# Seven-product block scheme for part of the gate/up projection, with a flat x layout and reworked latent-query evacuation

A Trainium2 kernel in Tile, reviewed for correctness before it was run.

## The reference

~~~python
import jax, jax.numpy as jnp
from jax import lax
import numpy as np
D_MODEL = 2048
BATCH = 1
SEQ = 256
DEPTH = 1
CHUNK = 64
QUERY_BLOCK = 128
SB_HEADS = 8
SB_HEAD_DIM = 128
MLA_HEADS = 8
MLA_NOPE_DIM = 128
MLA_ROPE_DIM = 64
MLA_V_DIM = 128
MLA_Q_RANK = 768
MLA_KV_RANK = 512
N_BRANCHES = 2
D_FF = -(-8 * D_MODEL // (3 * 256)) * 256
ROPE_THETA = 10000.0
NORM_EPS = 1e-6
NEG_INF = -1e30
SB_WIDTH = SB_HEADS * SB_HEAD_DIM
MLA_QK_DIM = MLA_NOPE_DIM + MLA_ROPE_DIM
IN_WIDTHS = [SB_WIDTH, SB_WIDTH, SB_WIDTH, MLA_Q_RANK, MLA_KV_RANK, MLA_ROPE_DIM, N_BRANCHES * D_MODEL]
D_IN = int(sum(IN_WIDTHS))
IN_OFFSETS = [int(o) for o in np.cumsum(IN_WIDTHS)[:-1]]
kernel_name = "sandwich_gated_stickbreaking_mla_swiglu"
def rms_norm(x, g):
    xf = x.astype(jnp.float32)
    y = xf * lax.rsqrt(jnp.mean(xf * xf, axis=-1, keepdims=True) + NORM_EPS)
    return (y * g.astype(jnp.float32)).astype(x.dtype)
def rope(x, positions):
    half = MLA_ROPE_DIM // 2
    inv_freq = ROPE_THETA ** (-jnp.arange(half, dtype=jnp.float32) / half)
    ang = positions.astype(jnp.float32)[..., None] * inv_freq
    if x.ndim == 4:
        ang = ang[:, :, None, :]
    cos, sin = jnp.cos(ang), jnp.sin(ang)
    xf = x.astype(jnp.float32)
    x1, x2 = xf[..., :half], xf[..., half:]
    return jnp.concatenate([x1 * cos - x2 * sin, x2 * cos + x1 * sin], axis=-1).astype(x.dtype)
def to_blocks(t):
    b, s = t.shape[:2]
    return jnp.moveaxis(t.reshape(b, s // QUERY_BLOCK, QUERY_BLOCK, *t.shape[2:]), 1, 0)
def from_blocks(t):
    t = jnp.moveaxis(t, 0, 1)
    return t.reshape(t.shape[0], -1, *t.shape[3:])
def stick_breaking_attention(q, k, v):
    seq = k.shape[1]
    scale = SB_HEAD_DIM ** -0.5
    key_pos = jnp.arange(seq)
    def one_block(args):
        qb, blk = args
        z = jnp.einsum('bqhd,bkhd->bhqk', qb, k).astype(jnp.float32) * scale
        q_pos = blk * QUERY_BLOCK + jnp.arange(QUERY_BLOCK)
        valid = key_pos[None, :] < q_pos[:, None]
        log_keep = jnp.where(valid, jax.nn.log_sigmoid(-z), 0.0)
        log_suffix = lax.cumsum(log_keep, axis=3, reverse=True) - log_keep
        w = jnp.where(valid, jnp.exp(jax.nn.log_sigmoid(z) + log_suffix), 0.0)
        return jnp.einsum('bhqk,bkhd->bqhd', w.astype(v.dtype), v)
    n_blocks = q.shape[1] // QUERY_BLOCK
    return from_blocks(lax.map(one_block, (to_blocks(q), jnp.arange(n_blocks))))
def mla_attention(q_nope, q_rope, k_nope, k_rope, v):
    seq = k_nope.shape[1]
    scale = MLA_QK_DIM ** -0.5
    key_chunk = jnp.arange(seq) // CHUNK
    def one_block(args):
        qn, qr, blk = args
        s = (jnp.einsum('bqhd,bkhd->bhqk', qn, k_nope)
             + jnp.einsum('bqhr,bkr->bhqk', qr, k_rope)).astype(jnp.float32) * scale
        q_chunk = (blk * QUERY_BLOCK + jnp.arange(QUERY_BLOCK)) // CHUNK
        allowed = key_chunk[None, :] <= q_chunk[:, None]
        p = jax.nn.softmax(jnp.where(allowed, s, NEG_INF), axis=-1)
        return jnp.einsum('bhqk,bkhd->bqhd', p.astype(v.dtype), v)
    n_blocks = q_nope.shape[1] // QUERY_BLOCK
    out = lax.map(one_block, (to_blocks(q_nope), to_blocks(q_rope), jnp.arange(n_blocks)))
    return from_blocks(out)
def setup_inputs(seed: int = 0) -> dict:
    key = jax.random.key(seed)
    ks = jax.random.split(key, 20)
    f32 = jnp.float32
    def w(k, shape, fan_in):
        return jax.random.normal(k, shape, f32) * fan_in ** -0.5
    def gain(k, dim):
        return 1.0 + 0.1 * jax.random.normal(k, (DEPTH, dim), f32)
    x = jax.random.normal(ks[0], (BATCH, SEQ, D_MODEL), f32)
    offsets = jax.random.randint(ks[1], (BATCH, 1), 0, 4096) * CHUNK
    positions = (offsets + jnp.arange(SEQ, dtype=jnp.int32)[None, :]).astype(jnp.int32)
    return {
        "x": x,
        "positions": positions,
        "norm_pre_mix": gain(ks[2], D_MODEL),
        "w_in": w(ks[3], (DEPTH, D_MODEL, D_IN), D_MODEL),
        "b_gate": 0.1 * jax.random.normal(ks[4], (DEPTH, N_BRANCHES * D_MODEL), f32),
        "q_norm": gain(ks[5], MLA_Q_RANK),
        "w_uq": w(ks[6], (DEPTH, MLA_Q_RANK, MLA_HEADS * MLA_QK_DIM), MLA_Q_RANK),
        "kv_norm": gain(ks[7], MLA_KV_RANK),
        "w_ukv": w(ks[8], (DEPTH, MLA_KV_RANK, MLA_HEADS * (MLA_NOPE_DIM + MLA_V_DIM)), MLA_KV_RANK),
        "w_o_sb": w(ks[9], (DEPTH, SB_WIDTH, D_MODEL), SB_WIDTH),
        "w_o_mla": w(ks[10], (DEPTH, MLA_HEADS * MLA_V_DIM, D_MODEL), MLA_HEADS * MLA_V_DIM),
        "w_out": w(ks[11], (DEPTH, D_MODEL, D_MODEL), D_MODEL),
        "norm_post_mix": gain(ks[12], D_MODEL),
        "norm_pre_ffn": gain(ks[13], D_MODEL),
        "w_gate_up": w(ks[14], (DEPTH, D_MODEL, 2 * D_FF), D_MODEL),
        "w_down": w(ks[15], (DEPTH, D_FF, D_MODEL), D_FF),
        "norm_post_ffn": gain(ks[16], D_MODEL),
    }
def reference(x, positions, norm_pre_mix, w_in, b_gate, q_norm, w_uq, kv_norm, w_ukv,
              w_o_sb, w_o_mla, w_out, norm_post_mix, norm_pre_ffn, w_gate_up, w_down,
              norm_post_ffn):
    b, s, _ = x.shape
    h = x
    for l in range(DEPTH):
        u = rms_norm(h, norm_pre_mix[l])
        proj = u @ w_in[l]
        q_sb, k_sb, v_sb, q_lat, kv_lat, k_r, gate_logits = jnp.split(proj, IN_OFFSETS, axis=-1)
        q_sb = q_sb.reshape(b, s, SB_HEADS, SB_HEAD_DIM)
        k_sb = k_sb.reshape(b, s, SB_HEADS, SB_HEAD_DIM)
        v_sb = v_sb.reshape(b, s, SB_HEADS, SB_HEAD_DIM)
        y_sb = stick_breaking_attention(q_sb, k_sb, v_sb).reshape(b, s, SB_WIDTH) @ w_o_sb[l]
        q = (rms_norm(q_lat, q_norm[l]) @ w_uq[l]).reshape(b, s, MLA_HEADS, MLA_QK_DIM)
        q_nope, q_rope = q[..., :MLA_NOPE_DIM], rope(q[..., MLA_NOPE_DIM:], positions)
        kv = (rms_norm(kv_lat, kv_norm[l]) @ w_ukv[l]).reshape(b, s, MLA_HEADS, MLA_NOPE_DIM + MLA_V_DIM)
        k_nope, v_mla = kv[..., :MLA_NOPE_DIM], kv[..., MLA_NOPE_DIM:]
        k_rope = rope(k_r, positions)
        y_mla = mla_attention(q_nope, q_rope, k_nope, k_rope, v_mla).reshape(b, s, MLA_HEADS * MLA_V_DIM) @ w_o_mla[l]
        gates = jax.nn.sigmoid((gate_logits + b_gate[l]).astype(jnp.float32)).astype(h.dtype)
        g_sb, g_mla = gates[..., :D_MODEL], gates[..., D_MODEL:]
        mixed = (g_sb * y_sb + g_mla * y_mla) @ w_out[l]
        h = h + rms_norm(mixed, norm_post_mix[l])
        gu = rms_norm(h, norm_pre_ffn[l]) @ w_gate_up[l]
        g, up = gu[..., :D_FF], gu[..., D_FF:]
        h = h + rms_norm((jax.nn.silu(g) * up) @ w_down[l], norm_post_ffn[l])
    return h
_drawn_inputs = setup_inputs
def setup_inputs(seed=0):
    import zlib
    import numpy as np
    out = dict(_drawn_inputs(seed))
    spreads = {}
    factors = {'q_norm': 3.112}
    for name, (base, spread) in spreads.items():
        noise = np.random.default_rng([zlib.crc32(name.encode()), seed]).standard_normal(out[name].shape)
        drawn = base * np.exp(spread * noise) if base else spread * noise
        out[name] = __import__('jax').numpy.asarray(drawn.astype(out[name].dtype))
    for name, factor in factors.items():
        out[name] = (out[name] * factor).astype(out[name].dtype)
    return out
~~~

## The kernel before

This version passed the check below.

Parts that the change does not touch are left out, as marked.

~~~python
import math
from contextlib import ExitStack
import numpy as np
import concourse.bass as bass
import concourse.tile as tile
from concourse import mybir
from concourse.masks import make_identity
from concourse._compat import with_exitstack
F32 = mybir.dt.float32
F32R = mybir.dt.float32r
I32 = mybir.dt.int32
AF = mybir.ActivationFunctionType
ALU = mybir.AluOpType
AX = mybir.AxisListType
P = 128
D = 2048
T = 256
NH = 8
KD = D // P
FF = 5632
KF = FF // P
EPS = 1e-6
COLS = (("norm_pre_mix", KD), ("q_norm", 6), ("kv_norm", 4), ("norm_pre_ffn", KD), ("inv_freq", 1))
NEG = -1e30
MAGIC = 1.5 * 2.0 ** 23
LIM = 0.49999997
LATE = 4
AHEAD = 4
HEAD0 = 6
WARM = 7
HEAD = 2
TAIL = 2
SB_SCALE = 128 ** -0.5
MLA_SCALE = 192 ** -0.5
TWO_PI = 2.0 * math.pi
INV_2PI_BITS = 0x28BE60DB9391054A7F09D5F47D4D377036D8A5664F10E4107F9458EAF7AEF1586DC91B8E909374B8
INV_2PI_LEN = 320
def inv_two_pi_chunks(n):
    out, pos = [], 2
    for j in range(n):
        chunk = (INV_2PI_BITS >> (INV_2PI_LEN - pos - 12)) & 0xFFF
        out.append(float(chunk) * 2.0 ** -(pos + 12))
        pos += 12
    return out
@with_exitstack
def block_kernel(ctx: ExitStack, tc: tile.TileContext, a: dict, out: bass.AP):
    nc = tc.nc
    V, S, G, TE = nc.vector, nc.scalar, nc.gpsimd, nc.tensor
    const = ctx.enter_context(tc.tile_pool(name="const", bufs=1))
    big = ctx.enter_context(tc.tile_pool(name="big", bufs=1))
    wp = ctx.enter_context(tc.tile_pool(name="wp", bufs=3))
    sl = ctx.enter_context(tc.tile_pool(name="sl", bufs=52))
    tmp = ctx.enter_context(tc.tile_pool(name="tmp", bufs=2))
    pmm = ctx.enter_context(tc.tile_pool(name="pmm", bufs=2, space=bass.MemoryType.PSUM))
    pat = ctx.enter_context(tc.tile_pool(name="pat", bufs=4, space=bass.MemoryType.PSUM))
    def slot(name, dt=F32):
        return sl.tile([P, 2, T], dt, tag="slot", name=name)
    def at_bank(name):
        return pat.tile([P, 512], F32, tag="at", name=name)
    def mm_pair(name):
        return pmm.tile([P, 2, 512], F32, tag="mm", name=name)
    packed = const.tile([P, sum(n for _, n in COLS)], F32, tag="packed", name="packed")
# ... lines 63 to 69 left out
    ones = const.tile([P, P], F32, tag="ones", name="ones")
    V.memset(ones, 1.0)
    streams, split_ins = {}, [None, None]
    def unit(stream, cols_n, ends=None, loads=None):
        off = streams.get(stream, 0)
        streams[stream] = off + P * cols_n
        src = a[stream][off:off + P * cols_n].rearrange("(p c) -> p c", p=P)
        raw = wp.tile([P, 1024], F32, tag="raw", name=f"raw_{stream}_{off}", bufs=4)
        hi = wp.tile([P, 1024], F32R, tag="hi", name=f"hi_{stream}_{off}", bufs=4)
        lo = wp.tile([P, 1024], F32R, tag="lo", name=f"lo_{stream}_{off}", bufs=4)
        at = 0
        for end in loads or (cols_n,):
            nc.sync.dma_start(raw[:, at:end], src[:, at:end])
            at = end
        at = 0
        for end in ends or (cols_n,):
            cs = slice(at, end)
            split_ins[0] = S.activation(hi[:, cs], raw[:, cs], AF.Copy)
            split_ins[1] = V.tensor_tensor(lo[:, cs], raw[:, cs], hi[:, cs].bitcast(F32), op=ALU.subtract)
            at = end
        return hi, lo
    xs = big.tile([P, KD, 2, T], F32R, tag="A", name="xs")
    xT = [None] * 8
    def load_x(queue, k, n):
        if k % 2 == 0:
            xT[k // 2] = slot(f"xT{k // 2}")
        return queue.dma_start(xT[k // 2][:, k % 2:k % 2 + n], a["xT"][:, k:k + n, :]).ins
    def split_x(k):
        x_t = xT[k // 2][:, k % 2]
        S.activation(xs[:, k, 0], x_t, AF.Copy, scale=gpre[:, k:k + 1])
        return V.scalar_tensor_tensor(xs[:, k, 1], x_t, gpre[:, k:k + 1], xs[:, k, 0].bitcast(F32),
                                      op0=ALU.mult, op1=ALU.subtract).ins
    def rsqrt(r, v):
        t = slot("newton").rearrange("p a b -> p (a b)")[:, :r.free_size()]
        S.activation(r, v, AF.Sqrt)
        V.reciprocal(r, r)
        V.tensor_tensor(t, r, r, op=ALU.mult)
        V.tensor_tensor(t, t, v, op=ALU.mult)
        V.tensor_scalar(t, t, -0.5, 1.5, op0=ALU.mult, op1=ALU.add)
        V.tensor_tensor(r, r, t, op=ALU.mult)
    def col_sums(acc, name):
        ps = at_bank(f"{name}_col")
        for t in range(2):
            TE.matmul(ps[:, t:t + 1], lhsT=acc[:, t * P:(t + 1) * P], rhs=ones[:, 0:1], start=t == 0, stop=True,
                      skip_group_check=True)
        return ps[:, 0:2]
    def spread(col, name, u, *rows):
        b = const.tile([P, 2, P], F32, tag="spread", name=f"{name}_b", bufs=2)
        for t in range(2):
            V.tensor_scalar_mul(b[:, t], ones, col[:, t:t + 1])
        def rest():
            ps = at_bank(f"{name}_row")
            for t in range(2):
                TE.matmul(ps[:, t * P:t * P + P], lhsT=b[:, t], rhs=ident, start=t == 0, stop=True,
                          skip_group_check=True)
            for row, factor in rows:
                S.activation(row, ps[:, :T], AF.Copy, scale=factor)
        at_unit(u, rest)
    hooks, count = {}, [0]
    def at_unit(u, *fns):
        hooks.setdefault(u, []).extend(fns)
    def unit_done(mm):
        u = count[0]
        count[0] += 1
        with tc.issue_after(mm.ins), tc.issue_after(split_ins[0].ins), tc.issue_after(split_ins[1].ins):
            for fn in hooks.pop(u, ()):
                fn()
    def pair(name, stream, K, per, rhs):
        ps = mm_pair(f"{name}_ps")
        for u in range(K // per):
            hi, lo = unit(stream, per * 2 * P)
            for i in range(per):
                k = u * per + i
                for j in range(2):
                    o = (i * 2 + j) * P
                    r = rhs(k)
                    TE.matmul(ps[:, j, :], lhsT=hi[:, o:o + P], rhs=r, start=k == 0, stop=False,
                              skip_group_check=True)
                    mm = TE.matmul(ps[:, j, 0:T], lhsT=lo[:, o:o + P], rhs=r[:, 0], start=False, stop=k == K - 1,
                                   skip_group_check=True)
            unit_done(mm)
        return ps
    def fold(ps, row, out_t):
        tb = tmp.tile([P, 2, T], F32, tag="t2", name="tb", bufs=6)
        S.activation(tb, ps[:, :, T:], AF.Copy)
        V.tensor_tensor(out_t, ps[:, :, 0:T], tb, op=ALU.add)
        if row is not None:
            V.tensor_tensor(out_t, out_t, row[:, None, :].to_broadcast([P, 2, T]), op=ALU.mult)
    def token(name, stream, K, lhs, done=None):
        if done:
            ps = [mm_pair(f"{name}_ps{t}")[:, 0] for t in range(2)]
        else:
            both = mm_pair(f"{name}_ps")
            ps = [both[:, t] for t in range(2)]
        n = K // 2
        late = LATE if done else 0
        order = [(u, t) for u in range(n - late) for t in range(2)]
        order += [(u, t) for t in range(2) for u in range(n - late, n)]
        w = {}
        for u, t in order:
            if u not in w:
                w[u] = unit(stream, 1024)
            hi, lo = w[u]
            ts = slice(t * P, t * P + P)
            for i in range(2):
                k = u * 2 + i
                l = lhs(k)
                cs = slice(i * 512, i * 512 + 512)
                TE.matmul(ps[t], lhsT=l[0][:, ts], rhs=hi[:, cs], start=k == 0, stop=False)
                TE.matmul(ps[t], lhsT=l[1][:, ts], rhs=hi[:, cs], start=False, stop=False)
# ... lines 180 to 187 left out
    r0 = const.tile([P, T], F32, tag="r", name="r0")
    r0c = const.tile([P, 2], F32, tag="r0c", name="r0c")
# ... lines 190 to 192 left out
    r0c_sq = const.tile([P, 2], F32, tag="r0c_sq", name="r0c_sq")
    acc_x = []
    def x_stats():
        ssx = slot("ssx")
        for c in range(8):
            sq = ssx if c == 0 else tmp.tile([P, 2, T], F32, tag="t2", name=f"sq{c}", bufs=6)
# ... lines 199 to 205 left out
    def x_scale():
        vc = const.tile([P, 2], F32, tag="vxc", name="vxc")
# ... lines 208 to 211 left out
    ident = const.tile([P, P], F32, tag="ident", name="ident")
    negones = const.tile([P, P], F32, tag="negones", name="negones")
    negT = const.tile([P, P], F32, tag="negT", name="negT")
    negT_r = const.tile([P, P], F32R, tag="negT_r", name="negT_r")
    negones_r = const.tile([P, P], F32R, tag="negones_r", name="negones_r")
    perm = const.tile([P, P], F32, tag="perm", name="perm")
    both = const.tile([P, P], F32, tag="both", name="both")
    both_sw = const.tile([P, P], F32, tag="both_sw", name="both_sw")
    mask = const.tile([P, 384], F32, tag="mask", name="mask")
    sgn = const.tile([P, 1], F32, tag="sgn", name="sgn")
    def constants():
        make_identity(nc, ident)
        for b in range(4):
            o = b ^ 1
            G.tensor_copy(perm[:, b * 32:b * 32 + 32], ident[:, o * 32:o * 32 + 32])
            G.tensor_tensor(both[:, b * 32:b * 32 + 32], ident[:, b * 32:b * 32 + 32],
                            ident[:, (b ^ 2) * 32:(b ^ 2) * 32 + 32], op=ALU.add)
            G.tensor_tensor(both_sw[:, b * 32:b * 32 + 32], ident[:, o * 32:o * 32 + 32],
                            ident[:, (o ^ 2) * 32:(o ^ 2) * 32 + 32], op=ALU.add)
            G.memset(sgn[b * 32:b * 32 + 32], -1.0 if b % 2 == 0 else 1.0)
        G.memset(negones, -1.0)
        G.affine_select(negT, negones, pattern=[[-1, P]], compare_op=ALU.is_ge, fill=0.0, base=0,
# ... lines 234 to 239 left out
    def angles():
        posi = slot("posi", I32)[:, 0]
        S.dma_start(posi, a["positions"].partition_broadcast(P))
        ang, a1, a2 = slot("ang")[:, 0], slot("a1")[:, 0], slot("a2")[:, 0]
        turn, pr, pf = slot("turn")[:, 0], slot("pr")[:, 0], slot("pf")[:, 0]
        V.tensor_copy(ang, posi)
        V.tensor_scalar_mul(ang, ang, cols["inv_freq"])
        V.tensor_scalar_mul(a1, ang, 4097.0)
        V.tensor_tensor(a2, a1, ang, op=ALU.subtract)
        V.tensor_tensor(a1, a1, a2, op=ALU.subtract)
        V.tensor_tensor(a2, ang, a1, op=ALU.subtract)
        def wrap(t):
            V.tensor_scalar(pf, t, MAGIC, -MAGIC, op0=ALU.add, op1=ALU.add)
            V.tensor_tensor(t, t, pf, op=ALU.subtract)
        yield
        c = inv_two_pi_chunks(5)
        V.tensor_scalar_mul(turn, a1, c[0])
        V.tensor_copy(posi, turn)
        V.tensor_copy(pf, posi)
        V.tensor_tensor(turn, turn, pf, op=ALU.subtract)
        for part, j in ((a1, 1), (a2, 0), (a1, 2), (a2, 1)):
            V.tensor_scalar_mul(pr, part, c[j])
            wrap(pr)
            V.tensor_tensor(turn, turn, pr, op=ALU.add)
            wrap(turn)
            yield
        for part, j in ((a1, 3), (a2, 2), (a1, 4), (a2, 3)):
            V.tensor_scalar_mul(pr, part, c[j])
            V.tensor_tensor(turn, turn, pr, op=ALU.add)
        yield
        V.tensor_scalar_add(cost, turn, 0.25)
        for t in (turn, cost):
            wrap(t)
            V.tensor_scalar(t, t, LIM, -LIM, op0=ALU.min, op1=ALU.max)
        yield
        S.activation(sint, turn, AF.Sin, scale=TWO_PI)
        S.activation(cost, cost, AF.Sin, scale=TWO_PI)
        V.tensor_scalar_mul(sint, sint, sgn)
    trig_steps = angles()
    stat_steps = x_stats()
    for u in [*range(2, 17, 2), 17]:
        at_unit(u, lambda: next(stat_steps, None))
    at_unit(8, constants)
    at_unit(22, x_scale)
    for u in (17, 19, 21, 24, 26, 28, 30, 32, 33, 36):
        at_unit(u, lambda: next(trig_steps, None))
    lat = {}
    def first_products():
        both = [mm_pair(f"lat_q{p}_ps") for p in range(2)]
        ps = [[b[:, j] for j in range(2)] for b in both] + [[at_bank(f"lat_q2{j}_ps") for j in range(2)]]
        order = [(k, p) for k in range(KD - 2) for p in range(3)]
        order += [(k, p) for p in range(3) for k in range(KD - 2, KD)]
        w = {}
        for k, p in order:
            if k not in w:
                if k < 3:
                    loaded = load_x(nc.sync, k, 1 if k < 2 else 2)
                with ExitStack() as held:
                    for ins in split_ins if k else ():
                        held.enter_context(tc.issue_after(ins.ins))
                    xsplit = split_x(k)
                with tc.issue_after(loaded), tc.issue_after(xsplit):
                    w[k] = unit("w_lat", 768, (256, 768) if k < 3 else None, (256, 768) if k == 0 else None)
                if 2 * k + 4 < KD:
                    with tc.issue_after(split_ins[0].ins):
                        load_x(S, 2 * k + 4, 2)
            hi, lo = w[k]
            for j in range(2):
                o = (2 * p + j) * P
                TE.matmul(ps[p][j], lhsT=hi[:, o:o + P], rhs=xs[:, k], start=k == 0, stop=False, skip_group_check=True)
                mm = TE.matmul(ps[p][j][:, 0:T], lhsT=lo[:, o:o + P], rhs=xs[:, k, 0], start=False, stop=k == KD - 1,
                               skip_group_check=True)
            if p == 2:
                unit_done(mm)
            if k == KD - 1:
                yield ps[p]
    warm = at_bank("warm")
    for _ in range(WARM):
        TE.matmul(warm[:, :P], lhsT=ones, rhs=ones, start=True, stop=True)
    q_products = first_products()
    for nm, n in (("q", 6), ("kv", 4)):
        acc = slot(f"acc_{nm}")[:, 0]
        g = cols[f"{nm}_norm"]
        for p in range(n // 2):
            s = tmp.tile([P, 2, T], F32, tag="t2", name="s", bufs=6)
            if nm == "kv":
                fold(pair(f"lat_{nm}{p}", "w_lat", KD, 4, xk), None, s)
            else:
                tb = tmp.tile([P, 2, T], F32, tag="t2", name="tb", bufs=6)
                for j, half in enumerate(next(q_products)):
                    S.activation(tb[:, j], half[:, T:], AF.Copy)
                    V.tensor_tensor(s[:, j], half[:, 0:T], tb[:, j], op=ALU.add)
            sq = tmp.tile([P, 2, T], F32, tag="t2", name="sq", bufs=6)
            S.activation(sq, s, AF.Square)
            if p == 0:
                G.tensor_tensor(acc, sq[:, 0], sq[:, 1], op=ALU.add)
            else:
                G.tensor_tensor(acc, acc, sq[:, 0], op=ALU.add)
                G.tensor_tensor(acc, acc, sq[:, 1], op=ALU.add)
            for j in range(2):
                k = 2 * p + j
                t = slot(f"lat_{nm}_{k}", F32R)
                S.activation(t[:, 0], s[:, j], AF.Copy, scale=g[:, k:k + 1])
                V.scalar_tensor_tensor(t[:, 1], s[:, j], g[:, k:k + 1], t[:, 0].bitcast(F32),
                                       op0=ALU.mult, op1=ALU.subtract)
                lat[nm, k] = t
        lat[nm] = acc
    next(q_products, None)
    def rope_of(raw, name, swap, sums=None):
        ps = at_bank(f"{name}_sw")
        TE.matmul(ps[:, :T], lhsT=swap, rhs=raw, start=True, stop=True, skip_group_check=True)
        if sums is not None:
            TE.matmul(ps[:, T:], lhsT=sums, rhs=raw, start=False, stop=True, skip_group_check=True)
            raw = ps[:, T:]
        u = tmp.tile([P, 2, T], F32, tag="t2", name="u", bufs=6)
        u1, u2 = u[:, 0], u[:, 1]
        V.tensor_tensor(u1, raw, cost, op=ALU.mult)
        V.tensor_tensor(u2, ps[:, :T], sint, op=ALU.mult)
        return u1, u2
    kps = at_bank("kr_ps")
    kr_raw = wp.tile([P, 1024], F32, tag="raw", name="raw_w_kr", bufs=4)
    nc.sync.dma_start(kr_raw, a["w_kr"])
    kr_w = []
    for u in range(2):
        w = wp.tile([P, 8, P], F32R, tag=("hi", "lo")[u], name=f"w_kr{u}", bufs=4)
        raw = kr_raw[:, u * 512:u * 512 + 512].rearrange("p (k c) -> p k c", k=8)
        split_ins[0] = S.activation(w[:, :, 0:64], raw, AF.Copy)
        split_ins[1] = V.tensor_tensor(w[:, :, 64:P], raw, w[:, :, 0:64].bitcast(F32), op=ALU.subtract)
        kr_w.append(w)
    for k in range(KD):
        mm = TE.matmul(kps, lhsT=kr_w[k // 8][:, k % 8], rhs=xs[:, k], start=k == 0, stop=k == KD - 1,
                       skip_group_check=True)
    unit_done(mm)
    kraw = slot("kraw")[:, 0]
    def take_k():
        kb = slot("kb")[:, 0]
        S.activation(kb, kps[:, T:], AF.Copy)
        V.tensor_tensor(kraw, kps[:, 0:T], kb, op=ALU.add)
        V.tensor_tensor(kraw, kraw, r0, op=ALU.mult)
    at_unit(count[0] + 4, take_k)
    qsb, ksb, vsb = [], [], []
    def proj_q(p):
        ps = pair(f"q_sb{p}", "w_q", KD, 4, xk)
        t = slot(f"q_sb{p}")
        fold(ps, r0q, t)
        qsb.append(t)
    def proj_k(p):
        ps = pair(f"k_sb{p}", "w_k", KD, 4, xk)
        t = slot(f"k_sb{p}")
        fold(ps, r0, t)
        ksb.append(t)
    def proj_v(c):
        ps = token(f"v_sb{c}", "w_v", KD, lambda k: halves(xk(k)))
        for t in range(2):
            v = slot(f"v_sb{c}{t}")
            V.tensor_scalar_mul(v.rearrange("p a b -> p (a b)"), ps[t], r0c[:, t:t + 1])
            vsb.append(v)
    def rope_k():
        u1, u2 = rope_of(kraw, "k", both_sw, both)
        V.tensor_tensor(krr, u1, u2, op=ALU.add)
    at_unit(39, rope_k)
    rlat = slot("rlat")
    rq, rkv = rlat[:, 0], rlat[:, 1]
    rkvc = const.tile([P, 2], F32, tag="rkvc", name="rkvc")
    rqc = const.tile([P, 2], F32, tag="rqc", name="rqc")
    def lat_scale(r, nm, n, u, row, factor):
        v = const.tile([P, 2], F32, tag=f"v_{nm}", name=f"v_{nm}")
        V.scalar_tensor_tensor(v, col_sums(lat[nm], nm), 1.0 / n, r0c_sq, op0=ALU.mult, op1=ALU.mult)
        V.tensor_scalar_add(v, v, EPS)
        rsqrt(r, v)
        V.tensor_tensor(r, r, r0c, op=ALU.mult)
        spread(r, nm, u, (row, factor))
    at_unit(28, lambda: lat_scale(rqc, "q", 768, 34, rq, MLA_SCALE))
# ... lines 413 to 432 left out
    for p in range(2):
        ps = pair(f"qr{p}", "w_uqr", 6, 3, lambda k: lat["q", k])
        s = tmp.tile([P, 2, T], F32, tag="t2", name="s", bufs=6)
# ... lines 436 to 455 left out
    def mla_scores(h):
# ... lines 457 to 463 left out
        mx = tmp.tile([P, 4], F32, tag="mx", name="mx", bufs=3)
# ... lines 465 to 490 left out
    last_exp = [None]
    def flat(t):
        return t.rearrange("p a b -> p (a b)")
    def below_diagonal(x):
# ... lines 495 to 584 left out
    def two_products(name, K, head, tail, weights, lhs, before, done):
# ... lines 586 to 589 left out
        for k, t in order:
# ... lines 591 to 604 left out
            if k == K - 1:
                done(ps[t], t)
    def two_sides(x):
        return [x[:, j * 512:j * 512 + 512] for j in range(2)]
    def turn_split(xs_t, name, i, out_list):
        tp = at_bank(f"{name}{i}")
        for j in range(2):
            f = 2 * i + j
            for t in range(2):
                o = j * T + t * P
                TE.transpose(tp[:, o:o + P], xs_t[t][:, f * P:f * P + P], ident)
        hi, lo = slot(f"{name}h{i}", F32R), slot(f"{name}l{i}", F32R)
        tp = tp.rearrange("p (j t) -> p j t", j=2)
        S.activation(hi, tp, AF.Copy)
        V.tensor_tensor(lo, tp, hi.bitcast(F32), op=ALU.subtract)
        for j in range(2):
            out_list.append((hi[:, j], lo[:, j]))
    mixed = []
    def out_proj(n):
        with tc.issue_after(last_exp[0].ins):
            for c in (n, 4 + n):
                for t in range(2):
                    S.activation(gates[c, t], gates[c, t], AF.Sigmoid)
        mts = []
        def mix(ps, t):
            m = [tmp.tile([P, 512], F32, tag="t2", name="m", bufs=6) for _ in range(2)]
            for j in range(2):
                V.tensor_tensor(m[j], ps[:, j], gates[4 * j + n, t], op=ALU.mult)
            V.tensor_tensor(m[0], m[0], m[1], op=ALU.add)
            mts.append(m[0])
        two_products(f"wo{n}", 8, HEAD, TAIL, lambda k: [two_sides(x) for x in unit("w_o", 1024)],
                     lambda k, j: halves((ysb, ymla)[j][k]), lambda t, k: None, mix)
        for i in range(2):
            at_unit(count[0] + 1 + i, lambda i=i: turn_split(mts, f"mixed{n}", i, mixed))
    for n in range(4):
        out_proj(n)
    ss1 = const.tile([P, 2, 4], F32, tag="ss1", name="ss1")
    ss2 = const.tile([P, 2, 4], F32, tag="ss2", name="ss2")
    mg, hres = {}, {}
    hs = big.tile([P, KD, 2, T], F32R, tag="A", name="hs")
    gf = cols["norm_pre_ffn"]
    def squares(ss, x, t, n):
        sq = tmp.tile([P, 512], F32, tag="t2", name="sqo", bufs=6)
        S.activation(sq, x, AF.Square, accum_out=ss[:, t, n:n + 1])
    ready = [None]
    def neg_rsqrt(ss, t, name, between=None):
        r, v, p, y = [const.tile([P, 1], F32, tag=f"{name}{i}{t}", name=f"{name}{i}{t}") for i in range(4)]
        V.tensor_reduce(p, ss[:, t, 0:3], axis=AX.X, op=ALU.add)
        V.tensor_scalar(p, p, 4.0 / D, 4.0 * EPS, op0=ALU.mult, op1=ALU.add)
        V.tensor_scalar(v, ss[:, t, 3:4], 4.0 / D, p, op0=ALU.mult, op1=ALU.add)
        act = S.activation(y, v, AF.Sqrt)
        if between:
            between()
        V.reciprocal(y, y)
        V.scalar_tensor_tensor(r, y, v, y, op0=ALU.mult, op1=ALU.mult)
        ready[0] = act.ins, V.scalar_tensor_tensor(r, r, 3.0, y, op0=ALU.subtract, op1=ALU.mult).ins
        return r
    def mg_part(ps, t, n):
        V.tensor_tensor(mg[t, n], ps, flat(gpost[n]), op=ALU.mult)
    r1s = [None, None]
    first_residual, roots, last_turn = [None, None], [], [None]
    def after_mix(ps, t):
        squares(ss1, ps, t, 3)
# ... lines 668 to 672 left out
    def residual(t, n):
        x_t = flat(xres[t * 4 + n])
        hres[t, n] = x_t
        first_residual[t] = V.scalar_tensor_tensor(x_t, mg[t, n], r1s[t], x_t, op0=ALU.mult, op1=ALU.add).ins
    def turned(t, n):
        ts = slice(t * P, t * P + P)
        tp = at_bank(f"tp{n}{t}")
        for kk in range(4):
            TE.transpose(tp[:, kk * P:kk * P + P], hres[t, n][:, kk * P:kk * P + P], ident)
        ks = slice(4 * n, 4 * n + 4)
        tp = tp.rearrange("p (k t) -> p k t", t=P)
        S.activation(hs[:, ks, 0, ts], tp, AF.Copy)
        last_turn[0] = V.tensor_tensor(hs[:, ks, 1, ts], tp, hs[:, ks, 0, ts].bitcast(F32), op=ALU.subtract).ins
    def later_residuals():
        with tc.issue_after(last_turn[0]):
            for n in range(2, 4):
                for t in range(2):
                    residual(t, n)
    at_unit(count[0] + 2, lambda: S.preload_act_table_set("sqrt_and_others"))
    for t in range(2):
        for n in range(4):
            mg[t, n] = flat(slot(f"mg{t}{n}"))
    ahead = [[[flat(slot(f"{nm}_w_gu{k}{j}", F32R)) for j in range(2)] for nm in ("hi", "lo")] for k in range(AHEAD)]
    def up_unit(c, k):
        off = streams.get("w_gu", 0)
        streams["w_gu"] = off + P * 1024
        src = a["w_gu"][off:off + P * 1024].rearrange("(p c) -> p c", p=P)
        raw = wp.tile([P, 1024], F32, tag="raw", name=f"raw_w_gu_{off}", bufs=4)
        nc.sync.dma_start(raw, src)
        g = gf[:, k:k + 1]
        if c == 0 and k < AHEAD:
            hi, lo = ahead[k]
            for j in range(2):
                cs = slice(j * 512, j * 512 + 512)
                split_ins[0] = S.activation(hi[j], raw[:, cs], AF.Copy, scale=g)
                split_ins[1] = V.scalar_tensor_tensor(lo[j], raw[:, cs], g, hi[j].bitcast(F32), op0=ALU.mult,
                                                      op1=ALU.subtract)
            return hi, lo
        hi = wp.tile([P, 1024], F32R, tag="hi", name=f"hi_w_gu_{off}", bufs=4)
        lo = wp.tile([P, 1024], F32R, tag="lo", name=f"lo_w_gu_{off}", bufs=4)
        split_ins[0] = S.activation(hi, raw, AF.Copy, scale=g)
        split_ins[1] = V.scalar_tensor_tensor(lo, raw, g, hi.bitcast(F32), op0=ALU.mult, op1=ALU.subtract)
        return two_sides(hi), two_sides(lo)
    first_units = {}
    for k in range(AHEAD):
        at_unit(count[0] + (11, 14, 19, 22)[k], lambda k=k: first_units.update({k: up_unit(0, k)}))
    for n in range(3):
        ps = token(f"wout{n}", "w_out", KD, lambda k: mixed[k])
        for t in range(2):
            squares(ss1, ps[t], t, n)
            mg_part(ps[t], t, n)
    at_unit(count[0] + 6, lambda: turned(0, 0))
    token("wout3", "w_out", KD, lambda k: mixed[k], after_mix)
    r2s = [None, None]
    def ffn_squares(t):
        with tc.issue_after(roots[1]):
            for n in range(4):
                squares(ss2, hres[t, n], t, n)
    def ffn_scale(t):
        r2s[t] = const.tile([P, 1], F32, tag=f"r2p{t}", name=f"r2p{t}")
        V.tensor_scalar_mul(r2s[t], neg_rsqrt(ss2, t, "r2"), -1.0)
    def weights(c, k):
        if k in first_units:
            return first_units.pop(k)
        if c:
            return up_unit(c, k)
        with tc.issue_after(first_residual[k >= HEAD0]):
            return up_unit(c, k)
    hid = []
    def up_out(ps, t, hts):
        s = tmp.tile([P, 512], F32, tag="t2", name="s", bufs=6)
        S.activation(s, ps[:, 0], AF.Silu, scale=r2s[t])
        ht = tmp.tile([P, 512], F32, tag="t2", name="ht", bufs=6)
        V.scalar_tensor_tensor(ht, ps[:, 1], r2s[t], s, op0=ALU.mult, op1=ALU.mult)
        hts.append(ht)
    def up(c):
        hts = []
        def before(t, k):
            for step, *at in steps.get((t, k), ()) if c == 0 else ():
                step(*at)
        two_products(f"gu{c}", KD, HEAD0 if c == 0 else HEAD, TAIL, lambda k: weights(c, k),
                     lambda k, j: halves(hs[:, k]), before, lambda ps, t: up_out(ps, t, hts))
        for i in range(2):
            at_unit(count[0] + 1 + i, lambda i=i: turn_split(hts, f"hid{c}", i, hid))
    steps = {(0, 0): [(turned, 0, 1)], (0, 5): [(turned, 1, 0), (later_residuals,)], (1, 0): [(turned, 1, 1)],
             (1, 2): [(turned, 0, 2)], (1, 3): [(turned, 1, 2)], (1, 4): [(turned, 0, 3)], (1, 5): [(turned, 1, 3)]}
    for t in range(2):
        at_unit(count[0] + 6 + t, lambda t=t: ffn_squares(t))
        at_unit(count[0] + 8 + t, lambda t=t: ffn_scale(t))
    for c in range(KF // 4):
        up(c)
    at_unit(count[0] + 2, lambda: S.preload_act_table_set("sqrt_and_others"))
    fin = big.tile([P, 3, D], F32, tag="A", name="fin")
    gout, fo = [fin[:, 2, n * 512:(n + 1) * 512] for n in range(4)], {}
    G.dma_start(fin[:, 2], a["norm_post_ffn"].partition_broadcast(P))
    G.tensor_scalar_mul(fin[:, 2], fin[:, 2], -1.0)
    ss3 = const.tile([P, 2, 4], F32, tag="ss3", name="ss3")
    def fo_part(ps, t, n):
        fo[t, n] = fin[:, t, n * 512:(n + 1) * 512]
        V.tensor_tensor(fo[t, n], ps, gout[n], op=ALU.mult)
    def finish(ps, t):
        squares(ss3, ps, t, 3)
        if t == 1:
            last = at_bank("last")
            TE.matmul(last, lhsT=ident, rhs=hres[t, 3], start=True, stop=False)
        r3 = neg_rsqrt(ss3, t, "r3", lambda: fo_part(ps, t, 3))
        if t == 1:
            diag = const.tile([P, P], F32, tag="diag", name="diag")
            S.activation(diag, ident, AF.Copy, scale=r3)
            TE.matmul(last, lhsT=diag, rhs=fo[t, 3], start=False, stop=True)
        for n in range(4):
            o = fo[t, n]
            if t == 1 and n == 3:
                S.activation(o, last, AF.Copy)
            else:
                V.scalar_tensor_tensor(o, o, r3, hres[t, n], op0=ALU.mult, op1=ALU.add)
            (S if t == 1 and n == 3 else nc.sync).dma_start(out[t * P:(t + 1) * P, n * 512:(n + 1) * 512], o)
    for n in range(3):
        ps = token(f"wd{n}", "w_down", KF, lambda k: hid[k])
        for t in range(2):
            squares(ss3, ps[t], t, n)
            fo_part(ps[t], t, n)
    token("wd3", "w_down", KF, lambda k: hid[k], finish)
def _feature_units(w, order, per):
    k = w.shape[0] // P
    u = w.reshape(k // per, per, P, w.shape[1])[..., order]
    u = u.reshape(k // per, per, P, len(order) // 256, 256)
    return np.ascontiguousarray(u.transpose(3, 0, 2, 1, 4)).reshape(-1)
def _token_units(w):
    k, n = w.shape[0] // P, w.shape[1] // 512
    return np.ascontiguousarray(w.reshape(k // 2, 2, P, n, 512).transpose(3, 0, 2, 1, 4)).reshape(-1)
def _columns(v):
    return np.ascontiguousarray(v.reshape(-1, P).T)
def _lay_out(x, positions, norm_pre_mix, w_in, b_gate, q_norm, w_uq, kv_norm, w_ukv, w_o_sb, w_o_mla, w_out,
             norm_post_mix, norm_pre_ffn, w_gate_up, w_down, norm_post_ffn):
    ar = np.arange
    inv_freq = np.tile((10000.0 ** (-ar(32) / 32)).astype(np.float32), 4).reshape(P, 1)
    x2 = x.reshape(T, D)
    w = w_in[0]
    uq, ukv, gu = w_uq[0], w_ukv[0], w_gate_up[0]
    kr = w[:, 4352:4416]
    uqh = uq.reshape(768, NH, 192)
    ukvh = ukv.reshape(512, NH, 256)
    wo = np.stack([w_o_sb[0], w_o_mla[0]], axis=1).reshape(8, P, 2, 4, 512).transpose(3, 0, 1, 2, 4)
    return {
        "xT": np.ascontiguousarray(x2.T.reshape(KD, P, T).transpose(1, 0, 2)),
        "x": np.ascontiguousarray(x2),
        "positions": np.ascontiguousarray(positions.reshape(T)),
        "columns": np.ascontiguousarray(np.concatenate(
            [_columns(norm_pre_mix), _columns(q_norm), _columns(kv_norm), _columns(norm_pre_ffn),
             inv_freq], axis=1)),
        "b_gate": np.ascontiguousarray(b_gate.reshape(2 * D)),
        "norm_post_mix": norm_post_mix.reshape(D),
        "norm_post_ffn": norm_post_ffn.reshape(D),
        "w_lat": np.concatenate([np.ascontiguousarray(w[:, 3072:3840]).reshape(-1),
                                 _feature_units(w, 3840 + ar(512), 4)]),
        "w_kr": np.ascontiguousarray(kr.reshape(KD, P, 64).transpose(1, 0, 2)).reshape(P, 1024),
        "w_q": _feature_units(w, ar(1024), 4),
        "w_k": _feature_units(w, 1024 + ar(1024), 4),
        "w_v": _token_units(w[:, 2048:3072]),
        "w_gate": _token_units(w[:, 4416:4416 + 2 * D]),
        "w_uqn": _feature_units(uqh[:, :, :128].reshape(768, 1024), ar(1024), 3),
        "w_uqr": _feature_units(uqh[:, :, 128:].reshape(768, 512), ar(512), 3),
        "w_ukn": _feature_units(ukvh[:, :, :128].reshape(512, 1024), ar(1024), 4),
        "w_ukv": _token_units(ukvh[:, :, 128:].reshape(512, 1024)),
        "w_o": np.ascontiguousarray(wo).reshape(-1),
        "w_out": _token_units(w_out[0]),
        "w_gu": np.ascontiguousarray(gu.reshape(KD, P, 2, KF // 4, 512).transpose(3, 0, 1, 2, 4)).reshape(-1),
        "w_down": _token_units(w_down[0]),
    }
def build(arrays):
    import concourse.bacc as bacc
    nc = bacc.Bacc("TRN2", target_bir_lowering=False, num_devices=1)
    a = {}
    for name, v in arrays.items():
        a[name] = nc.dram_tensor(f"in_{name}", v.shape, mybir.dt.from_np(v.dtype), kind="ExternalInput").ap()
    out = nc.dram_tensor("out_h", (T, D), F32, kind="ExternalOutput").ap()
    with tile.TileContext(nc) as tc:
        block_kernel(tc, a, out)
    return nc
def kernel(**inputs):
    from concourse.bass_utils import run_bass_kernel_spmd
    arrays = _lay_out(**{n: np.asarray(v) for n, v in inputs.items()})
    nc = build(arrays)
    r = run_bass_kernel_spmd(nc, [{f"in_{n}": v for n, v in arrays.items()}], core_ids=[0])
    return r.results[0]["out_h"].reshape(1, T, D)
~~~

## The change

For hidden chunks 1 to 5, four of the sixteen K tiles of the gate/up projection go through a Winograd 2x2 block scheme over two token halves, two K tiles and the gate/up halves. This takes seven products instead of eight and saves TensorE time. Token-side sums are built once and kept; weight-side sums are formed in place on the raw weight tiles, except `t3`, which has a slot of its own, and four shared partial products sit in their own PSUM banks until they are combined. The x load becomes a flat contiguous stream issued at a steadier rate, and the first two latent-query pairs are evacuated with the common `fold`.

~~~diff
--- before.py
+++ after.py
@@ -27,8 +27,10 @@
 LATE = 4
 AHEAD = 4
 HEAD0 = 6
 WARM = 7
+PAIRS = ((8, 10), (9, 11))
+FAST = range(1, 6)
 HEAD = 2
 TAIL = 2
 SB_SCALE = 128 ** -0.5
 MLA_SCALE = 192 ** -0.5
@@ -92,9 +94,10 @@
     xT = [None] * 8
     def load_x(queue, k, n):
         if k % 2 == 0:
             xT[k // 2] = slot(f"xT{k // 2}")
-        return queue.dma_start(xT[k // 2][:, k % 2:k % 2 + n], a["xT"][:, k:k + n, :]).ins
+        to = xT[k // 2][:, k % 2:k % 2 + n].rearrange("p a b -> p (a b)")
+        return queue.dma_start(to, a["xT"][k * P * T:(k + n) * P * T].rearrange("(p c) -> p c", p=P)).ins
     def split_x(k):
         x_t = xT[k // 2][:, k % 2]
         S.activation(xs[:, k, 0], x_t, AF.Copy, scale=gpre[:, k:k + 1])
         return V.scalar_tensor_tensor(xs[:, k, 1], x_t, gpre[:, k:k + 1], xs[:, k, 0].bitcast(F32),
@@ -299,11 +302,11 @@
                         held.enter_context(tc.issue_after(ins.ins))
                     xsplit = split_x(k)
                 with tc.issue_after(loaded), tc.issue_after(xsplit):
                     w[k] = unit("w_lat", 768, (256, 768) if k < 3 else None, (256, 768) if k == 0 else None)
-                if 2 * k + 4 < KD:
+                if k == 0 or k % 2 == 1 and 3 <= k < KD - 4:
                     with tc.issue_after(split_ins[0].ins):
-                        load_x(S, 2 * k + 4, 2)
+                        load_x(S, k + 3 if k else 4, 2)
             hi, lo = w[k]
             for j in range(2):
                 o = (2 * p + j) * P
                 TE.matmul(ps[p][j], lhsT=hi[:, o:o + P], rhs=xs[:, k], start=k == 0, stop=False, skip_group_check=True)
@@ -311,9 +314,9 @@
                                skip_group_check=True)
             if p == 2:
                 unit_done(mm)
             if k == KD - 1:
-                yield ps[p]
+                yield both[p] if p < 2 else ps[p]
     warm = at_bank("warm")
     for _ in range(WARM):
         TE.matmul(warm[:, :P], lhsT=ones, rhs=ones, start=True, stop=True)
     q_products = first_products()
@@ -323,13 +326,15 @@
         for p in range(n // 2):
             s = tmp.tile([P, 2, T], F32, tag="t2", name="s", bufs=6)
             if nm == "kv":
                 fold(pair(f"lat_{nm}{p}", "w_lat", KD, 4, xk), None, s)
+            elif p < 2:
+                fold(next(q_products), None, s)
             else:
-                tb = tmp.tile([P, 2, T], F32, tag="t2", name="tb", bufs=6)
                 for j, half in enumerate(next(q_products)):
-                    S.activation(tb[:, j], half[:, T:], AF.Copy)
-                    V.tensor_tensor(s[:, j], half[:, 0:T], tb[:, j], op=ALU.add)
+                    tb = tmp.tile([P, T], F32, tag="t2", name="tb", bufs=6)
+                    S.activation(tb, half[:, T:], AF.Copy)
+                    V.tensor_tensor(s[:, j], half[:, 0:T], tb, op=ALU.add)
             sq = tmp.tile([P, 2, T], F32, tag="t2", name="sq", bufs=6)
             S.activation(sq, s, AF.Square)
             if p == 0:
                 G.tensor_tensor(acc, sq[:, 0], sq[:, 1], op=ALU.add)
@@ -692,14 +697,16 @@
     for t in range(2):
         for n in range(4):
             mg[t, n] = flat(slot(f"mg{t}{n}"))
     ahead = [[[flat(slot(f"{nm}_w_gu{k}{j}", F32R)) for j in range(2)] for nm in ("hi", "lo")] for k in range(AHEAD)]
+    def up_raw(c, k):
+        off = (c * KD + k) * P * 1024
+        raw = wp.tile([P, 1024], F32, tag="raw", name=f"raw_w_gu_{off}", bufs=4)
+        nc.sync.dma_start(raw, a["w_gu"][off:off + P * 1024].rearrange("(p c) -> p c", p=P))
+        return raw
     def up_unit(c, k):
-        off = streams.get("w_gu", 0)
-        streams["w_gu"] = off + P * 1024
-        src = a["w_gu"][off:off + P * 1024].rearrange("(p c) -> p c", p=P)
-        raw = wp.tile([P, 1024], F32, tag="raw", name=f"raw_w_gu_{off}", bufs=4)
-        nc.sync.dma_start(raw, src)
+        raw = up_raw(c, k)
+        off = (c * KD + k) * P * 1024
         g = gf[:, k:k + 1]
         if c == 0 and k < AHEAD:
             hi, lo = ahead[k]
             for j in range(2):
@@ -739,13 +746,117 @@
         with tc.issue_after(first_residual[k >= HEAD0]):
             return up_unit(c, k)
     hid = []
     def up_out(ps, t, hts):
-        s = tmp.tile([P, 512], F32, tag="t2", name="s", bufs=6)
-        S.activation(s, ps[:, 0], AF.Silu, scale=r2s[t])
-        ht = tmp.tile([P, 512], F32, tag="t2", name="ht", bufs=6)
-        V.scalar_tensor_tensor(ht, ps[:, 1], r2s[t], s, op0=ALU.mult, op1=ALU.mult)
+        own = isinstance(ps, list)
+        gate, lin = ps if own else (ps[:, 0], ps[:, 1])
+        s = gate if own else tmp.tile([P, 512], F32, tag="t2", name="s", bufs=6)
+        S.activation(s, gate, AF.Silu, scale=r2s[t])
+        ht = lin if own else tmp.tile([P, 512], F32, tag="t2", name="ht", bufs=6)
+        V.scalar_tensor_tensor(ht, lin, r2s[t], s, op0=ALU.mult, op1=ALU.mult)
         hts.append(ht)
+    sums = {}
+    def token_sums():
+        t0, t1 = slice(0, P), slice(P, T)
+        ka, kb = [slice(PAIRS[0][i], PAIRS[-1][i] + 1) for i in range(2)]
+        def quarters(name):
+            t = tmp.tile([P, 512], F32, tag="t2", name=name, bufs=6)
+            return [t[:, i * T:i * T + T].rearrange("p (k t) -> p k t", t=P) for i in range(2)], t
+        def whole(o, k, t):
+            V.tensor_tensor(o, hs[:, k, 0, t].bitcast(F32), hs[:, k, 1, t].bitcast(F32), op=ALU.add)
+        (a21, a11), _ = quarters("a1")
+        (a22, a12), _ = quarters("a2")
+        for o, k, t in ((a21, ka, t1), (a22, kb, t1), (a11, ka, t0), (a12, kb, t0)):
+            whole(o, k, t)
+        (s1, s2), s12 = quarters("s12")
+        (s3, s4), s34 = quarters("s34")
+        V.tensor_tensor(s1, a21, a22, op=ALU.add)
+        V.tensor_tensor(s2, s1, a11, op=ALU.subtract)
+        V.tensor_tensor(s3, a11, a21, op=ALU.subtract)
+        V.tensor_tensor(s4, a12, s2, op=ALU.subtract)
+        for i, x in ((0, s12), (2, s34)):
+            hi, lo = flat(slot(f"sum_h{i}", F32R)), flat(slot(f"sum_l{i}", F32R))
+            S.activation(hi, x, AF.Copy)
+            V.tensor_tensor(lo, x, hi.bitcast(F32), op=ALU.subtract)
+            for j in range(2):
+                for p in range(2):
+                    o = slice(j * T + p * P, j * T + p * P + P)
+                    sums[i + j, p] = hi[:, o], lo[:, o]
+    def split_part(x, name):
+        hi, lo = flat(slot(f"{name}h", F32R)), flat(slot(f"{name}l", F32R))
+        split_ins[0] = S.activation(hi, x, AF.Copy)
+        split_ins[1] = V.tensor_tensor(lo, x, hi.bitcast(F32), op=ALU.subtract)
+        return hi, lo
+    def fast_pair(c, p, ps, q):
+        ka, kb = PAIRS[p]
+        ra, rb = up_raw(c, ka), up_raw(c, kb)
+        for r, k in ((ra, ka), (rb, kb)):
+            S.activation(r, r, AF.Copy, scale=gf[:, k:k + 1])
+        (b11, b12), (b21, b22) = two_sides(ra), two_sides(rb)
+        def rows(k, t):
+            return hs[:, k, 0, t * P:t * P + P], hs[:, k, 1, t * P:t * P + P]
+        def product(to, x, w, start=False, stop=False):
+            TE.matmul(to, lhsT=x[0], rhs=w[0], start=start, stop=False)
+            TE.matmul(to, lhsT=x[1], rhs=w[0], start=False, stop=False)
+            return TE.matmul(to, lhsT=x[0], rhs=w[1], start=False, stop=stop)
+        ends = dict(start=p == 0, stop=p == len(PAIRS) - 1)
+        product(q[0], rows(ka, 0), split_part(b11, f"fb11{c}{p}"), **ends)
+        product(ps[0][:, 0], rows(kb, 0), split_part(b21, f"fb21{c}{p}"))
+        product(ps[0][:, 1], sums[3, p], split_part(b22, f"fb22{c}{p}"))
+        t3 = flat(slot(f"ft3{c}{p}"))
+        V.tensor_tensor(t3, b22, b12, op=ALU.subtract)
+        V.tensor_tensor(b12, b12, b11, op=ALU.subtract)
+        product(q[3], sums[0, p], split_part(b12, f"ft1{c}{p}"), **ends)
+        product(q[2], sums[2, p], split_part(t3, f"fu3{c}{p}"), **ends)
+        V.tensor_tensor(b22, b22, b12, op=ALU.subtract)
+        product(q[1], sums[1, p], split_part(b22, f"ft2{c}{p}"), **ends)
+        V.tensor_tensor(b21, b21, b22, op=ALU.subtract)
+        return product(ps[1][:, 0], rows(kb, 1), split_part(b21, f"ft4{c}{p}"))
+    def up_fast(c):
+        if not sums:
+            token_sums()
+        hts, ps, w, q = [], {}, {}, []
+        order = [(k, t) for t in range(2) for k in range(HEAD)] + [(2, 0), (2, 1), (3, 0), (3, 1), "pair0"]
+        order += [(k, t) for k in range(4, 8) for t in range(2)] + ["pair1", "collect"]
+        order += [(k, t) for k in (12, 13) for t in range(2)] + [(k, t) for t in range(2) for k in (14, 15)]
+        for step in order:
+            if step == "collect":
+                q1 = tmp.tile([P, 512], F32, tag="t2", name="q1", bufs=6)
+                S.activation(q1, q[0], AF.Copy)
+                add = [tmp.tile([P, 512], F32, tag="t2", name=f"q{i}", bufs=6) for i in range(3)]
+                V.tensor_tensor(add[0], q[1], q1, op=ALU.add)
+                V.tensor_tensor(add[1], q[2], add[0], op=ALU.add)
+                V.tensor_tensor(add[0], q[3], add[0], op=ALU.add)
+                V.tensor_tensor(add[2], q[3], add[1], op=ALU.add)
+                add = [[q1, add[0]], [add[1], add[2]]]
+                continue
+            if isinstance(step, str):
+                p = int(step[-1])
+                if not q:
+                    q.extend(at_bank(f"q{c}{i}") for i in range(4))
+                mm = fast_pair(c, p, ps, q)
+                unit_done(mm)
+                unit_done(mm)
+                continue
+            k, t = step
+            if t not in ps:
+                ps[t] = mm_pair(f"gu{c}_ps{t}")
+            if k not in w:
+                w[k] = up_unit(c, k)
+            hi, lo = w[k]
+            x = [hs[:, k, i, t * P:t * P + P] for i in range(2)]
+            for j in range(2):
+                TE.matmul(ps[t][:, j], lhsT=x[0], rhs=hi[j], start=k == 0, stop=False)
+                TE.matmul(ps[t][:, j], lhsT=x[1], rhs=hi[j], start=False, stop=False)
+                mm = TE.matmul(ps[t][:, j], lhsT=x[0], rhs=lo[j], start=False, stop=k == KD - 1)
+            if t == 1:
+                unit_done(mm)
+            if k == KD - 1:
+                for j in range(2):
+                    V.tensor_tensor(add[t][j], ps[t][:, j], add[t][j], op=ALU.add)
+                up_out(add[t], t, hts)
+        for i in range(2):
+            at_unit(count[0] + 1 + i, lambda i=i: turn_split(hts, f"hid{c}", i, hid))
     def up(c):
         hts = []
         def before(t, k):
             for step, *at in steps.get((t, k), ()) if c == 0 else ():
@@ -759,9 +870,9 @@
     for t in range(2):
         at_unit(count[0] + 6 + t, lambda t=t: ffn_squares(t))
         at_unit(count[0] + 8 + t, lambda t=t: ffn_scale(t))
     for c in range(KF // 4):
-        up(c)
+        up_fast(c) if c in FAST else up(c)
     at_unit(count[0] + 2, lambda: S.preload_act_table_set("sqrt_and_others"))
     fin = big.tile([P, 3, D], F32, tag="A", name="fin")
     gout, fo = [fin[:, 2, n * 512:(n + 1) * 512] for n in range(4)], {}
     G.dma_start(fin[:, 2], a["norm_post_ffn"].partition_broadcast(P))
@@ -807,16 +918,17 @@
              norm_post_mix, norm_pre_ffn, w_gate_up, w_down, norm_post_ffn):
     ar = np.arange
     inv_freq = np.tile((10000.0 ** (-ar(32) / 32)).astype(np.float32), 4).reshape(P, 1)
     x2 = x.reshape(T, D)
+    xk = x2.T.reshape(KD, P, T)
     w = w_in[0]
     uq, ukv, gu = w_uq[0], w_ukv[0], w_gate_up[0]
     kr = w[:, 4352:4416]
     uqh = uq.reshape(768, NH, 192)
     ukvh = ukv.reshape(512, NH, 256)
     wo = np.stack([w_o_sb[0], w_o_mla[0]], axis=1).reshape(8, P, 2, 4, 512).transpose(3, 0, 1, 2, 4)
     return {
-        "xT": np.ascontiguousarray(x2.T.reshape(KD, P, T).transpose(1, 0, 2)),
+        "xT": np.concatenate([xk[:2].reshape(-1), xk[2:].reshape(-1, 2, P, T).transpose(0, 2, 1, 3).reshape(-1)]),
         "x": np.ascontiguousarray(x2),
         "positions": np.ascontiguousarray(positions.reshape(T)),
         "columns": np.ascontiguousarray(np.concatenate(
             [_columns(norm_pre_mix), _columns(q_norm), _columns(kv_norm), _columns(norm_pre_ffn),
~~~

## The check

The check is the build for the chip, then a run in the instruction-level simulator with its race detector on. The run must end, and the outputs must be finite and agree with the reference within bounds. The ways it can end:

A. it passes
B. a data race: two accesses to the same memory (SBUF, PSUM or DRAM) that nothing orders, a PSUM bank conflict among them
C. a semaphore race: a wait that different increments can meet, or an increment or clear that is not ordered with a wait and can change what the wait sees
D. deadlock or hang: instructions wait on each other for ever, whether the build finds the cycle, the simulator stops, or the run times out
E. NaN or inf turns up in an output or on the way
F. wrong values: finite, but they differ from the reference by more than the check allows
G. a read of memory that was never written or still holds another tile's data, or an access out of bounds
H. the build refuses the kernel: no space, an operand or instruction that the hardware rules do not allow, or a check of the builder such as low-precision accumulation
I. the chip stops the program with an error

## The review, before the run

**Algebra.** Take A11/A12 as the t0 rows at ka/kb, A21/A22 as the t1 rows, and B by K tile and gate/up half.
- `token_sums` gives S1=A21+A22, S2=S1-A11, S3=A11-A21, S4=A12-S2.
- `fast_pair` forms T3=b22-b12 first, then T1=b12-b11, T2=b22-T1, and finally b21-T2.
- The last is minus the usual T4, so adding it into `ps[1][:, 0]` has the right sign.
- C21: q0+q1+q2 = A21·B11+A22·T2, and adding A22·(B21-T2) gives A21·B11+A22·B21.
- C22: adding S1·T1 to q0+q1+q2 gives A21·B12+A22·B22.
- C12: q0+q1+q3 = A11·(B12-B22)+S1·B22, and adding S4·B22 leaves A11·B12+A12·B22.
- `collect` builds exactly these sums.
- The original b21 and b22 are split before they are overwritten, in traced order, so Tile orders the write after the reads.

**Indices.** The slices are 8:10 and 10:12, and p picks 8+p and 10+p. `order` visits k 0–7 and 12–15; the pairs cover 8–11. `(c * KD + k) * P * 1024` matches the [c, k, p, 2, 512] layout of `w_gu`, and slow chunks use it too, so no stream offset is lost.

**PSUM.** `pmm` takes 4 banks and `pat` 4, all eight.
- The four q tiles need every `at` bank, which makes this the likeliest place for a deadlock.
- Other `at` users are the two `turn_split` hooks at base+1 and base+2. `unit_done` reaches those after (1,1) and (2,1), before "pair0".
- No hook falls between pair0 and collect in chunks 1–5. The next chunk's transposes come after collect has read q.
- Unit count is 12 ordinary plus 2×2, which is 16 as before.

**Accumulation flags.** Each q bank starts at p==0 and stops on the last matmul of p==1. Each `ps[t][:, j]` starts at k==0 before any pair and stops at k==15. Every group has its own bank, so no start clears another group. Each V instruction takes one PSUM input.

**Slots, 52.** hres takes 8, earlier hid at most 20 at chunk 5, sums 4. That leaves 20 for 15 transients per pair; pair1 can wait on pair0's releases, in code order. After chunk 5 the sums are released. The end needs 44+8=52, as before.

**Tag t2, 6 slots.** At chunk 1, two `ht` tiles plus a1, a2, s12 and s34 make six, and the two Silu tiles free on their own. At collect four tiles are needed and the old `ht` tiles have been transposed. `up_out` then works in place on them, elementwise at equal addresses. The [P, T] `tb` shares the tag at the maximum size.

**Raw tiles, 4 slots.** ra and rb follow k3 (pair0) or k7 (pair1) in DMA order. Their readers depend only on earlier work.

**x load.** Tiles 0 and 1 are stored singly, then seven pairs as [p, 2, t]. The loads are 0, 1 and 2 on sync, then 4 at k=0 and 6, 8, 10, 12, 14 at k=3, 5, 7, 9, 11. All n=2 loads start at an even k, and every load precedes its `split_x`. The statistics step for tile pair c, at unit 2+2c, also comes later.

**Latent q.** `both[p]` is the [P, 2, 512] pair that `fold` expects. Both banks are fully written, and V's read waits on S's `tb`.

**Types.** Every matmul operand in the fast path is an F32R tile written by S or V. The `hs` reads are bitcast to F32 as in existing code. All operands start at partition 0.

**Numerics.** The sums grow about 2x (S4) and 1.7x (T2), so dropped lo·lo terms and cancellation grow a few times, over 4 of 16 K tiles in 5 of 11 chunks. x and w stay in the same hi/lo split, so the error should remain near fp32 level. Token halves have similar scale before `r2s` is applied.

Least trust goes to `fast_pair` with `collect`: it holds every `at` bank across other work, and it is where precision is spent.

Chances: A 88, B 1, C 0.5, D 4, E 0.5, F 3, G 1, H 1.5, I 0.5.

Forecast: A.

## The result

The version passed the check. It also gave the right result on a Trainium2 chip.

## Which parts matter

Each of these was run through the same check:

- the change without its part at lines 96 to 305 (from `return queue.dma_start(xT[k // 2][:, k % 2:k % 2 + n], a["xT"][:, k:k `) of the kernel before: was refused by the build ("IndexError: too many indices for AP: access pattern is 1-dimensional, but 3 were indexed /   line 962, in build: block_kernel(tc, a, out) /   line 330, in block_kernel: fold(next(q_products), None, s)")
- the change without its part at lines 743 to 763 (from `s = tmp.tile([P, 512], F32, tag="t2", name="s", bufs=6)`) of the kernel before: passed the check

## Why

The full version passed the check and gave the right result on a Trainium2 chip. Two runs with a part left out bear on it. What follows on single lines is reading, except where a run is named.

**x layout and loader belong together.** `_lay_out` now makes `xT` one flat array: tiles 0 and 1 stored singly, then seven pairs stored as [p, 2, t]. `load_x` takes `a["xT"][k * P * T:(k + n) * P * T]`, so every `n=2` load must begin at an even k of at least 2. The schedule gives 2 on the sync queue, 4 at k=0, and 6, 8, 10, 12, 14 at k=3, 5, 7, 9, 11. Leaving out the part that holds the new loader and schedule made the build stop with "too many indices for AP", because the old three-index slice met the flat array. That run shows only the dependence. A two-tile load at k=0 would fit the shapes and bring in mixed rows (not run).

**Weight offsets come from (c, k).** `up_fast` asks for tiles in the order 0, 1, 2, 3, 8, 10, 4, 5, 6, 7, 9, 11, 12 and on. `up_raw` computes `off = (c * KD + k) * P * 1024`, which matches the [c, k, p, 2, 512] order of `w_gu`. With the old running counter in `streams`, the second tile of `fast_pair(c, 0, ...)`, tile 10, would have received tile 5's position in the stream. The result would be finite wrong values (not run).

**Seven products.** `q[0]`, `q[1]`, `q[2]`, `q[3]` hold A11·B11, S2·T2, S3·T3 and S1·T1. `collect` forms q0+q1+q3 for token half 0's linear side, q0+q1+q2 for half 1's gate and all four for half 1's linear side. The last weight term is `V.tensor_tensor(b21, b21, b22, op=ALU.subtract)`, that is B21 minus T2, so it is added rather than subtracted. b21 and b22 are overwritten after their own `split_part`, and b12, whose old value is never split, after `t3` has read it, so Tile sees the reads first. Computing T1 in place before `t3` would have fed T1 into T3 (not run).

**PSUM groups.** Each q bank starts at `p == 0` and stops at `p == 1`. `ps[t][:, j]` starts at `k == 0`, and `order` runs k=0 and 1 for both halves before "pair0". The Trainium skill's page "PSUM — Partial Sum Buffer" says a start clears the written bits of the whole bank in the quadrants the matmul writes. Here each open group has a bank of its own.

**Banks and slots.** The four q tiles need all of `pat`. Both `turn_split` hooks fire at the second and third `unit_done` of a chunk, after (1,1) and (2,1), ahead of "pair0". The two calls to `unit_done(mm)` per pair keep the count at 16 (12 + 4). Of the 52 slots, chunk 5 holds 8 (`hres`) + 20 (`hid`) + 4 (`sums`), which leaves 20. If `FAST` reached chunk 10, it would hold 8 + 40 + 4 = 52 and `split_part` would find no slot (not run). At `token_sums` the `t2` tag is exactly full: two `ht` tiles and a1, a2, s12, s34.

**What the runs do not settle.** Without the fast scheme (lines 743 to 763) the check also passed, so the flat x stream, the `fold` reuse and `up_raw` stand without it. No run tests the bank hold, the slot margin or the in-place order singly. The size of the added rounding error was not shown, only that it stayed within bounds.

## On a chip

A simulator pass alone leaves open how the split float32r products round on silicon once block sums are involved, which nothing shown states. The reported chip run was right, so this is closed for that run's inputs. The gain in time is not shown anywhere.

## The review in hindsight

The forecast was right. The algebra section decided it: it expanded three of the four outputs (the fourth is the plain A11·B11 + A12·B21) and found that the last weight term is minus the usual one, so the added product has the right sign. The offset line mattered as much, since the fast path takes weight tiles out of stream order and the review tied `(c * KD + k) * P * 1024` to the host layout.

The deadlock worry over the `at` banks was answered by counting `unit_done` calls and placing both `turn_split` hooks ahead of "pair0". The slot and `t2` counts also hold on a second count.

The numerics paragraph is the softest: "near fp32 level" is a judgement about growth of the sums, with no figure set against the check's bounds. The run supports the outcome and not the estimate.

## What to carry to other kernels

When a host array changes its layout, check every index of it in the kernel: the run without the new loader failed in the build on exactly that. When a loop begins to take stream tiles out of order, check that the offset comes from the indices and not from a running counter. For a block scheme with fewer products, expand every output, and check each in-place step against the last read of the old value. Do not let two accumulation groups that each have a start be open at once in the same PSUM bank and quadrant, since the PSUM page says a start clears a whole bank's written bits in the quadrants it writes.
